# A change to a kernel

A Trainium2 kernel in Tile. Each change is traced through the code before it is run; then its result is given, and at the end why.

## The inputs

From the reference program:

~~~python
D_MODEL = 2048
BATCH = 1
SEQ = 512
DEPTH = 2
GRID_W = 64
CTX_LEN = 256
HEAD_DIM = 128
HALF_DIM = HEAD_DIM // 2
AXIS_FREQS = HEAD_DIM // 4
ROPE_THETA = 10000.0
N_HEADS_A = 8
N_KV_A = 2
N_HEADS_B = 8
N_KV_B = 2
G_A = N_HEADS_A // N_KV_A
G_B = N_HEADS_B // N_KV_B
Q_BLOCK = 128
WINDOW = 128
BAND = Q_BLOCK + 2 * WINDOW
ATTN_SCALE = HEAD_DIM ** -0.5
NEG_INF = -1e30
Q_W = (N_HEADS_A + N_HEADS_B) * HEAD_DIM
KV_A_W = N_KV_A * HEAD_DIM
KV_B_W = N_KV_B * HEAD_DIM
KV_W = 2 * KV_A_W + 2 * KV_B_W
ATTN_WIDTH = Q_W
EVEN_IN = Q_W + KV_W + ATTN_WIDTH
POOL_WIDTH = D_MODEL
POOL_SIZES = (2, 4, 8, 16)
N_POOL_GROUPS = len(POOL_SIZES)
POOL_GROUP = POOL_WIDTH // N_POOL_GROUPS
ODD_IN = 2 * POOL_WIDTH
EPS = 1e-6
N_EVEN = (DEPTH + 1) // 2
N_ODD = DEPTH // 2
DEPTH_2 = 1
SB_HEADS = D_MODEL // (2 * HEAD_DIM)
RET_HEADS = D_MODEL // (2 * HEAD_DIM)
SB_WIDTH = SB_HEADS * HEAD_DIM
RET_WIDTH = RET_HEADS * HEAD_DIM
MIX_WIDTH = SB_WIDTH + RET_WIDTH
RET_CHUNK = 128
def setup_inputs(seed=0):
    out = dict(first_inputs(seed))
    for name, value in second_inputs(seed + 1).items():
        if name != "x":
            out[name + "_2"] = value
    return out
def setup_inputs(seed=0):
    import zlib
    import numpy as np
    out = dict(_drawn_inputs(seed))
    spreads = {}
    factors = {'ev_pre_g': 2.772,
     'ev_post_g': 3.002,
     'ev_q_norm': 8.0,
     'ev_k_norm': 8.0,
     'ev_sink': 8.0,
     'od_post_g': 3.659,
     'norm_gain_2': 4.48,
     'sb_q_gain_2': 8.0,
     'sb_k_gain_2': 8.0,
     'ret_norm_gain_2': 8.0}
    for name, (base, spread) in spreads.items():
        noise = np.random.default_rng([zlib.crc32(name.encode()), seed]).standard_normal(out[name].shape)
        drawn = base * np.exp(spread * noise) if base else spread * noise
        out[name] = __import__('jax').numpy.asarray(drawn.astype(out[name].dtype))
    for name, factor in factors.items():
        out[name] = (out[name] * factor).astype(out[name].dtype)
    return out
~~~

## The kernel

This version passes the check below. Parts that the changes do not touch are left out, as marked.

~~~python
import heapq
from contextlib import ExitStack
import numpy as np
import concourse.bass as bass
import concourse.tile as tile
from concourse import mybir
from concourse._compat import with_exitstack
F32 = mybir.dt.float32
F32R = mybir.dt.float32r
AF = mybir.ActivationFunctionType
ALU = mybir.AluOpType
AX = mybir.AxisListType
PSUM = bass.MemoryType.PSUM
DRAM = bass.MemoryType.DRAM
D = 2048
T = 512
CT = 256
HD = 128
KT = D // 128
# ... lines 20 to 29 left out
    off = 0
# ... lines 31 to 73 left out
        self.now = 0
# ... lines 75 to 77 left out
        self.rate = 0.0
        self.credit = 0.0
    def at(self, dt, fn):
        self.n += 1
        heapq.heappush(self.q, (self.now + dt, self.n, fn))
    def tick(self):
        self.now += 1
        while self.q and self.q[0][0] <= self.now:
            heapq.heappop(self.q)[2]()
        if self.bg is not None:
            self.credit += self.rate
            while self.credit >= 1:
                self.credit -= 1
                if next(self.bg, None) is None:
                    break
# ... lines 93 to 98 left out
def kernel_body(ctx: ExitStack, tc: tile.TileContext, a):
    nc = tc.nc
    act, dve, pool_e, pe, sp = nc.scalar, nc.vector, nc.gpsimd, nc.tensor, nc.sync
    ctx.enter_context(tc.manual_schedule())
    nc.scalar.preload_act_table_set("natural_log_exp_and_others")
    gp = ctx.enter_context(tc.tile_pool(name="gp", bufs=1))
    wp = ctx.enter_context(tc.tile_pool(name="wp", bufs=3))
    lp = ctx.enter_context(tc.tile_pool(name="lp", bufs=3))
    pp = ctx.enter_context(tc.tile_pool(name="pp", bufs=1, space=PSUM))
    dp = ctx.enter_context(tc.tile_pool(name="dp", bufs=1, space=DRAM))
    g0 = pp.tile([128, 512], F32, name="g0")
    g1 = pp.tile([128, 512], F32, name="g1")
    bs = pp.tile([128, 1024], F32, name="bs")
    bt = pp.tile([128, 1024], F32, name="bt")
    bo = pp.tile([128, 512], F32, name="bo")
    bm = pp.tile([128, 512], F32, name="bm")
    S0, S1, T0, T1 = bs[:, 0:512], bs[:, 512:1024], bt[:, 0:512], bt[:, 512:1024]
    GB = [g0, g1]
    xd = dp.tile([KT, 128, T], F32, name="xd")
    yd = dp.tile([KT, 128, T], F32, name="yd")
    hhi = gp.tile([128, KT, T], F32R, name="hhi")
    hlo = [None] * KT
    vt = gp.tile([128, 384], F32, name="vt")
    cst = gp.tile([128, 706], F32, name="cst")
    ones = gp.tile([128, 128], F32, name="ones")
# ... lines 124 to 126 left out
    modv = gp.tile([128, 7, KT], F32, name="modv")
# ... lines 128 to 133 left out
    ident = cv("ident")
    tk = Ticker()
    def copy_a(out, in_):
        act.activation(out, in_, AF.Copy)
    def sub(out, x, y):
        dve.tensor_tensor(out=out, in0=x, in1=y, op=ALU.subtract)
    def add(out, x, y):
        dve.tensor_tensor(out=out, in0=x, in1=y, op=ALU.add)
    def mul(out, x, y):
        dve.tensor_tensor(out=out, in0=x, in1=y, op=ALU.mult)
    def split(src, hi, lo):
        copy_a(hi, src)
        sub(lo, src, hi)
    def mm3(out, ahi, alo, bhi, blo, start, stop):
        pe.matmul(out, lhsT=ahi, rhs=bhi, start=start, stop=False)
        pe.matmul(out, lhsT=ahi, rhs=blo, start=False, stop=False)
        pe.matmul(out, lhsT=alo, rhs=bhi, start=False, stop=stop)
    def rsqrt_mean(out, in_, n):
        act.activation(out, in_, AF.Ln, bias=eps_c, scale=1.0 / n)
        act.activation(out, out, AF.Exp, scale=-0.5)
    def silu_to(out, src, t1, t2):
        act.activation(t1, src, AF.Abs)
        act.activation(t1, t1, AF.Exp, scale=-1.0)
        act.activation(t1, t1, AF.Ln, bias=one_c)
        dve.scalar_tensor_tensor(out=t2, in0=src, scalar=0.0, in1=t1, op0=ALU.min, op1=ALU.subtract)
        act.activation(t2, t2, AF.Exp)
# ... lines 160 to 166 stand in the diff
            pcs, off = [], 0
# ... lines 168 to 216 stand in the diff
    kvw = ev_w[:, D:D + 1024]
    L1 = []
    def l1(kind, i):
        c0 = {"q": 0, "z": D + 1024, "kA": D, "vA": D + 256, "kB": D + 512, "vB": D + 768}[kind] + 128 * i
        L1.append((kind, i, c0))
# ... lines 222 to 240 left out
    spec_outer(1, [(kvw, 0, 1024)])
    for _, _, c0 in L1:
# ... lines 243 to 249 stand in the diff
    spec_wout(ev_o)
    spec_outer(1, [(od_w, 0, 512), (od_w, D, 384)])
    for j in L2:
# ... lines 253 to 255 left out
        else:
            c0 = 128 * j[1] + (D if j[0] == "z" else 0)
# ... lines 258 to 265 left out
    def kinner(bank, done):
        for c in range(2):
            hi, lo = feed.take()
# ... lines 269 to 277 left out
    def kouter(nk, width, items, pre):
        for c in range(KT // nk):
            hi, lo = feed.take()
            for kk in range(nk):
                k = c * nk + kk
                pre(k)
                for bank, off in items:
                    s = slice(kk * width + off, kk * width + off + 128)
                    mm3(bank, hi[:, s], lo[:, s], hhi[:, k, :], hlo[k], k == 0, k == KT - 1)
                tk.tick()
    st = ExitStack()
    sg = st.enter_context(tc.tile_pool(name="sg", bufs=1))
# ... lines 290 to 292 left out
    def vload(i, r, src, n, dst=None):
        sp.dma_start(out=vrow[r:r + n, i, :] if dst is None else vrow[r:r + n, i, dst[0]:dst[1]], in_=src)
    r16 = lambda v: v.rearrange("(r c) -> r c", c=128)
    vload(0, 0, r16(a["c"][0]), 16)
    vload(0, 16, r16(a["c_ctx"]), 16)
    vload(0, 32, r16(a["c_2"][0]), 16)
# ... lines 299 to 309 stand in the diff
    vload(1, 0, r16(a["od_mod_b"][0]), 48)
    vload(1, 48, r16(a["b_ada_2"][0]), 48)
# ... lines 312 to 334 left out
    def vcol(i, r, n=1):
        return vt[:, 128 * i + r:128 * i + r + n]
    csil = sg.tile([128, KT, 32], F32, name="csil")
    s1 = sg.tile([128, 48], F32, name="s1")
    s2 = sg.tile([128, 48], F32, name="s2")
    silu_to(sil, vt[:, 0:48], s1, s2)
    dve.memset(csil, 0.0)
    dve.tensor_copy(csil[:, :, 0], sil[:, 0:16])
    dve.tensor_copy(csil[:, :, 1], sil[:, 16:32])
    chi = sg.tile([128, KT, CT], F32R, name="chi")
# ... lines 345 to 384 stand in the diff
        for hf in range(2):
            s = ss.tile([128, 8, 256], F32, tag="slab", name="slab")
            for v in range(2):
                c0 = v * D + 128 * kb
                sp.dma_start(
                    out=s[:, :, 128 * v:128 * v + 128],
                    in_=modw[hf * 1024:(hf + 1) * 1024, c0:c0 + 128].rearrange("(k p) c -> p k c", p=128),
# ... lines 392 to 397 stand in the diff
    def start_gemv(kb):
        hs = slabs.pop(kb)
        for kt in range(16):
            j = kt % 4
# ... lines 402 to 410 left out
    def start_h(kb):
        ev = st2.pop(kb)
        for v in range(2):
            pe.matmul(bm[:, 256 + 2 * v:258 + 2 * v], lhsT=ev[:, 128 * v:128 * v + 128], rhs=cv("sel"), start=True, stop=True)
        ab = sg.tile([128, 4], F32, tag="ab", name="ab", bufs=2)
        dve.tensor_scalar(out=ab[:, 0:2], in0=bm[:, 256:258], scalar1=vcol(0, 48 + kb), scalar2=None, op0=ALU.add)
        dve.tensor_scalar(out=ab[:, 2:4], in0=bm[:, 258:260], scalar1=vcol(0, 64 + kb), scalar2=1.0, op0=ALU.add, op1=ALU.add)
# ... lines 418 to 424 stand in the diff
        hi, lo = feed.take()
        for bank, off in ((g0, 0), (g1, 128), (bo, 256)):
            mm3(bank, hi[:, off:off + 128], lo[:, off:off + 128], hhi[:, k, :], hlo[k], k == 0, k == 15)
# ... lines 428 to 440 stand in the diff
    MODS = {
        "ev_gate": (modw, 2 * D, 0, vcol(0, 48 + 32, 16)),
        "od_shift": (od_mw, 0, 0, vcol(1, 0, 16)),
        "od_scale": (od_mw, D, 0, vcol(1, 16, 16)),
        "od_gate": (od_mw, 2 * D, 0, vcol(1, 32, 16)),
# ... lines 446 to 449 left out
    done_mods = set()
    def mod_stream():
        jobs = [(n, ch, kt) for n in MODI for ch in range(4) for kt in range(16)]
        tiles = {}
# ... lines 454 to 532 stand in the diff
        if norm:
            s = pool.tile([128, T], F32, tag="t3", name="t3")
            act.activation(s, bank, AF.Square)
        mul(t1, bank, cos)
        mul(t2[0:64, :], bank[64:128, :], sin[0:64, :])
        mul(t2[64:128, :], bank[0:64, :], sin[64:128, :])
        if not norm:
            add(t1, t1, t2)
            finish(t1)
            return
        pool_e.tensor_tensor(out=t1, in0=t1, in1=t2, op=ALU.add)
        def later():
            pe.matmul(bm, lhsT=ones, rhs=s, start=True, stop=True)
# ... lines 546 to 552 stand in the diff
    cosg = ap.tile([128, T], F32, name="cosg")
    sing = ap.tile([128, T], F32, name="sing")
    def load_const(t, n):
        o, w = CONSTS[n]
        sp.dma_start(out=t, in_=a["consts"][:, o:o + w])
    def gain_tables(r, rs):
        load_const(cosg, "cos1")
        load_const(sing, "sin1")
        if r is not None:
# ... lines 562 to 569 stand in the diff
            ap.tile([128, T + CT], F32R, tag="khi", name="khi", bufs=2),
            ap.tile([128, T + CT], F32R, tag="klo", name="klo", bufs=2),
# ... lines 572 to 576 left out
    def k_done(h):
        def fin(t):
            if h < 2:
                split(t, kvt[h][0][:, 0:T], kvt[h][1][:, 0:T])
# ... lines 581 to 588 stand in the diff
                pe.transpose(bm[:, 128 * j:128 * j + 128], t[:, 128 * j:128 * j + 128], ident)
            b3 = bm[:, :].rearrange("p (s d) -> p s d", d=128)
            if h < 2:
# ... lines 592 to 604 stand in the diff
        for h in range(2):
            act.activation(jk[:, 0:128], ba[:, 128 * h:128 * h + 128], AF.Square, accum_out=ssk[:, 2 * t + h:2 * t + h + 1])
    rsqrt_mean(ssk, ssk, HD)
    for t in range(2):
        ba, bb = (S0, S1) if t == 0 else (T0, T1)
        kcs = tp.tile([128, 768], F32, tag="p", name="kcs")
        for h in range(4):
# ... lines 612 to 616 left out
            kc[t, h] = kt_
        for h in range(4):
            v = (ba if h < 2 else bb)[:, 256 + 128 * (h % 2):384 + 128 * (h % 2)]
            if h < 2:
# ... lines 621 to 641 stand in the diff
        t2 = pool.tile([128, T], F32, tag="t2", name="t2")
        o = pool.tile([128, T], F32, tag="zs", name="zs")
        silu_to(o, bank, t1, t2)
        zs[h] = o
    qt = {}
    def q_done(h, bank):
        def fin(t):
            qh = ap.tile([128, T], F32R, tag="qh", name="qh", bufs=2)
            ql = ap.tile([128, T], F32R, tag="ql", name="ql", bufs=2)
            split(t, qh, ql)
            qt[h] = (qh, ql)
# ... lines 653 to 657 left out
    def attn(h):
# ... lines 659 to 666 left out
        def scores(j):
# ... lines 668 to 680 left out
            sv = bs[:, n0:768]
# ... lines 682 to 697 left out
        def trans(j):
            p, n0 = pexp.pop(j)
            hf = j // 2
            if j % 2 == 0:
                pts[hf] = (
                    tp.tile([128, 6, 256], F32R, tag="pth", name="pth", bufs=1),
                    tp.tile([128, 6, 256], F32R, tag="ptl", name="ptl", bufs=1),
                )
            ph, pl = pts[hf]
            nb_ = (768 - n0) // 128
            for i in range(nb_):
                pe.transpose(bt[:, 128 * i:128 * i + 128], p[:, n0 + 128 * i:n0 + 128 * i + 128], ident)
            qs = slice(128 * (j % 2), 128 * (j % 2) + 128)
            base = blocks(j)[0] - (0 if isA else hf)
            nx = len(blocks(j))
            tv = bt[:, 0:128 * nb_].rearrange("p (s q) -> p s q", q=128)
            if isA:
                segs = [(0, 6, 0)]
            else:
                segs = [(0, nx, base), (nx, nx + 2, 3)] if base + nx != 3 else [(0, nx + 2, base)]
            for s0, s1_, d0 in segs:
                n = s1_ - s0
                split(tv[:, s0:s1_, :], ph[:, d0:d0 + n, qs], pl[:, d0:d0 + n, qs])
        def pv(hf):
            ph, pl = pts.pop(hf)
            vhi, vlo = kvt[kv][2], kvt[kv][3]
            o = bo[:, 256 * hf:256 * hf + 256]
            if isA:
                todo = [(i, i, 0, 256) for i in range(6)]
            else:
                todo = [(4, 3, 0, 256), (5, 4, 0, 256)]
                for s in range(hf, hf + 3):
                    js = [j for j in (2 * hf, 2 * hf + 1) if s in blocks(j)]
                    c0 = 128 * (js[0] - 2 * hf)
                    todo.append((s, s - hf, c0, c0 + 128 * len(js)))
            for n, (vi, sl, c0, c1) in enumerate(todo):
# ... lines 734 to 750 stand in the diff
        split(vraw[h], kvt[h][2], kvt[h][3])
    tk.rate = 1.0
    for n, (kind, i, c0) in enumerate(L1):
        def done(bank, kind=kind, i=i):
# ... lines 755 to 758 left out
            elif kind == "kB":
                rope_prep(bank, cosg, sing, tp, False, k_done(2 + i))
            else:
                v_done(i + (2 if kind == "vB" else 0), bank)
# ... lines 763 to 769 stand in the diff
        wout_kouter(banks)
        lay[0] += 1
# ... lines 772 to 774 left out
        wl = ws.enter_context(tc.tile_pool(name=f"wo{layer}", bufs=1))
        ot = wl.tile([128, KT, T], F32, name="ot") if layer < 3 else None
        xs_ = wl.tile([128, KT, T], F32, name="xs") if layer < 3 else None
        xl = {}
        accs = {}
        def load_x(m):
# ... lines 781 to 793 stand in the diff
            if layer == 1:
                t = xl.pop(m)
                b = [S0, S1][m % 2]
# ... lines 797 to 804 left out
        def evac(m, bank):
# ... lines 806 to 809 left out
            def tmp(n):
                return wl.tile([128, T], F32, tag=n if m else "a" + n, name=n, bufs=1)
# ... lines 812 to 824 left out
        def evac3(m, bank):
# ... lines 826 to 832 left out
            def later():
# ... lines 834 to 838 left out
                if m >= KT - 4:
                    sp.dma_start(out=a["out"][0, :, 128 * m:128 * m + 128].rearrange("(s p) f -> p s f", p=128),
                                 in_=ob[:, :, c:c + 128])
                elif m % 4 == 3:
                    sp.dma_start(out=a["out"][0, :, 128 * (m - 3):128 * m + 128].rearrange("(s p) f -> p s f", p=128), in_=ob)
# ... lines 844 to 850 stand in the diff
            ev(m, b)
        for m in range(3, KT):
# ... lines 853 to 867 left out
        add(t, t, T1)
        rsqrt_mean(nb_, t, D)
        sh, scn = ("od_shift", "od_scale") if layer == 1 else ("ad_shift", "ad_scale")
        def make_h(k):
# ... lines 872 to 879 stand in the diff
            if "dbg" in a:
                sp.dma_start(out=a["dbg"][3 + layer, k], in_=x_)
            mul(v, x_, nb_)
            act.activation(v, v, AF.Identity, bias=mcol(sh, k), scale=mcol(scn, k))
            split(v, hhi[:, k, :], hlo[k])
# ... lines 885 to 891 stand in the diff
    kouter7([(g0, 0), (g1, 128), (S0, 256), (S1, 384), (T0, 512), (T1, 640), (bo, 768)], mk)
    tk.drain()
    ws.close()
    st = ExitStack()
# ... lines 896 to 901 stand in the diff
        if m % 4 == 0:
            plt[g] = (ap.tile([128, 4, T], F32R, tag="plh", name="plh", bufs=2), ap.tile([128, 4, T], F32R, tag="pll", name="pll", bufs=2))
        up = tp.tile([128, T + 16], F32, tag="up", name="up")
# ... lines 905 to 907 left out
        cur = up
        lo, hi = 0, T + 16
        step = 1
        ww = 2
        while ww <= w:
# ... lines 913 to 919 left out
            cur, lo, hi = nx, lo2, hi2
# ... lines 921 to 933 left out
    def z2_done(m, bank):
        t1 = tp.tile([128, T], F32, tag="t1", name="t1")
        t2 = tp.tile([128, T], F32, tag="t2", name="t2")
        o = tp.tile([128, T], F32, tag="zs", name="zs", bufs=5)
# ... lines 938 to 944 left out
    for n, j in enumerate(L2):
        bank = GB[n % 2]
        if j[0] == "p":
            g, i = j[1], j[2]
            if i % 2 == 0:
                wcur = feed.take()
            hi, lo = (w_[:, :].rearrange("p (k c) -> p k c", c=256) for w_ in wcur)
            c = slice(128 * (i % 2), 128 * (i % 2) + 128)
            ph, pl = plt[g]
# ... lines 954 to 960 stand in the diff
        elif j[0] == "u":
            kinner(bank, lambda b, m=j[1]: u_done(m, b))
        else:
            kinner(bank, lambda b, m=j[1]: z2_done(m, b))
    need("od_gate")
    ws, mk = wout([S0, S1, T1], 2, st.close)
    tk.rate = 1.0
    kouter7([(g0, 0), (S0, 128), (g1, 256), (S1, 384), (T0, 512), (T1, 640), (bo, 768)], mk)
    tk.drain()
    ws.close()
    st = ExitStack()
    ap = st.enter_context(tc.tile_pool(name="ap3", bufs=1))
    tp = st.enter_context(tc.tile_pool(name="tp3", bufs=2))
# ... lines 974 to 987 left out
    zs = {}
    def qk_done(nm, h, bank):
        def fin(t):
            hi = ap.tile([128, T], F32R, tag=nm + "h", name=nm + "h", bufs=2)
            lo = ap.tile([128, T], F32R, tag=nm + "l", name=nm + "l", bufs=2)
            split(t, hi, lo)
            qk[nm, h] = (hi, lo)
# ... lines 995 to 997 left out
        s = tp.tile([128, T], F32, tag="t3", name="t3")
        act.activation(s, bank, AF.Square)
        g = gq if nm == "q" else vcol(2, 43)
        def later():
            pe.matmul(bm, lhsT=ones, rhs=s, start=True, stop=True)
            rsqrt_mean(s, bm, HD)
# ... lines 1004 to 1010 stand in the diff
        def later():
            for j in range(4):
                pe.transpose(bm[:, 128 * j:128 * j + 128], t[:, 128 * j:128 * j + 128], ident)
            b3 = bm[:, :].rearrange("p (s d) -> p s d", d=128)
            vh = ap.tile([128, 4, 128], F32R, tag="vh", name="vh", bufs=2)
            vl = ap.tile([128, 4, 128], F32R, tag="vl", name="vl", bufs=2)
            if h >= 8:
                mu = tp.tile([128, 4], F32, tag="mu", name="mu")
                vc = tp.tile([128, 4, 128], F32, tag="t2", name="t2")
                dve.reduce_sum(out=mu, in_=b3, axis=AX.X)
                dve.tensor_scalar(out=mu, in0=mu, scalar1=1.0 / HD, scalar2=None, op0=ALU.mult)
                sub(vc, b3, mu[:, :].unsqueeze(2).to_broadcast([128, 4, 128]))
# ... lines 1023 to 1029 stand in the diff
        kh, kl = qk.pop(("k", h))
        for i in range(4):
            s = slice(128 * i, 128 * i + 128)
            mm3(PS[i], kh[:, s], kl[:, s], qh[:, 128 * i:T], ql[:, 128 * i:T], True, True)
# ... lines 1034 to 1044 left out
    def sb_attn(h):
        d = {}
        def one():
# ... lines 1048 to 1060 left out
        def two():
# ... lines 1062 to 1071 left out
            for ps, c0, c1 in RNG:
                dve.tensor_tensor(out=zl[:, c0:c1], in0=zl[:, c0:c1], in1=ps, op=ALU.subtract)
                act.activation(zl[:, c0:c1], zl[:, c0:c1], AF.Exp)
            mask(zl)
            wh, wl_ = hl()
            split(zl, wh, wl_)
# ... lines 1078 to 1084 stand in the diff
        tk.at(6, two)
        tk.at(10, three)
    def ret_attn(h):
        d = {}
        def one():
            qk_scores(h)
            lg = float(np.log1p(-np.exp2(-5.0 - (h - 8))))
            dk = ap.tile([128, T], F32, tag="dk", name="dk", bufs=1)
            act.activation(dk, rel, AF.Exp, scale=lg)
# ... lines 1094 to 1100 left out
        def two():
            pv3(h, d["wh"], d["wl"])
            s = tp.tile([128, T], F32, tag="t3", name="t3")
            act.activation(s, bo, AF.Square)
            d["s"] = s
        def three():
# ... lines 1107 to 1113 stand in the diff
        tk.at(2, one)
        tk.at(5, two)
        tk.at(7, three)
    def done3(n, h, b):
        if n == "z":
            z_done(h, b, tp)
        elif n == "v":
            v3_done(h, b)
        else:
            qk_done(n, h, b)
    done3("q", 0, g0)
    done3("k", 0, g1)
    tk.tick()
    done3("q", 1, S0)
    done3("k", 1, S1)
    tk.tick()
    done3("z", 0, bo)
    v_hold = tp.tile([128, T], F32, tag="vhold", name="vhold", bufs=1)
    copy_a(v_hold, T1)
    v3_done(0, T0)
    for n, (nm, h) in enumerate(L3):
        if n == 2:
            v3_done(1, v_hold)
        kinner(GB[n % 2], lambda b, nm=nm, h=h: done3(nm, h, b))
    need("ad_gate")
    wout([g0, g1, T1], 3, st.close)
_INS = ["x", "c", "ctx", "c_ctx", "ev_mod_w", "ev_mod_b", "ev_pre_g", "ev_post_g", "ev_w_in", "ev_q_norm", "ev_k_norm",
# ... lines 1141 to 1158 left out
~~~

## The check

Each version is built for the chip and then run in the instruction-level simulator with its race detector on. The run must end, and the outputs must be finite and agree with the reference within bounds. A version can fail by a data race, a semaphore race, a deadlock, NaN or inf, wrong values, a read of memory that it has not written, or a refusal by the build. The simulator fills memory that was never written with NaN and refuses most reads of bytes that still belong to an earlier tile. Tile gives a tile its slot at its first write; tiles of one tag take their slots in the order in which the code first writes them, while other ready work may be reordered; a deadlock over slots is found when the kernel is built.

## Change 1, to the kernel above

~~~diff
--- before.py
+++ after.py
@@ -160,7 +160,7 @@
         mul(out, src, t2)
     specs = []
     def spec_inner(w, c0, k0, nk=8, nc_=128):
-        specs.append((nk * nc_, [(nk, nc_, 0, w[k0 * 128:(k0 + nk) * 128, c0:c0 + nc_])]))
+        specs.append((nk * nc_, [(nk, nc_, 0, w[k0 * 128:(k0 + nk) * 128, c0:c0 + nc_])], None))
     def spec_outer(nk, pieces):
         wtot = sum(n for _, _, n in pieces)
         for k0 in range(0, KT, nk):
@@ -168,49 +168,78 @@
             for w, c0, n in pieces:
                 pcs.append((nk, wtot, off, w[k0 * 128:(k0 + nk) * 128, c0:c0 + n]))
                 off += n
-            specs.append((nk * wtot, pcs))
+            specs.append((nk * wtot, pcs, None))
     class Feed:
         RAW = 4
         AHEAD = 2
         loaded = 0
-        split_n = 0
         cur = 0
         raw = {}
         tiles = {}
-        def load(self, i):
-            n, pcs = specs[i]
-            r = wp.tile([128, 1024], F32, tag="raw", name="raw", bufs=self.RAW)
-            for nk, w, off, src in pcs:
-                sp.dma_start(
-                    out=r[:, 0:nk * w].rearrange("p (k w) -> p k w", w=w)[:, :, off:off + src.shape[1]],
-                    in_=src.rearrange("(k p) c -> p k c", p=128),
-                )
-            self.raw[i] = r
+        split_done = set()
+        def load_more(self):
+            while self.loaded < len(specs):
+                i = self.loaded
+                if i >= self.RAW and i - self.RAW not in self.split_done:
+                    break
+                n, pcs, y0 = specs[i]
+                r = wp.tile([128, 1024], F32, tag="raw", name="raw", bufs=self.RAW)
+                if y0 is not None:
+                    if not (y0 in stored and y0 + 1 in stored):
+                        raise RuntimeError(f"y {y0} not stored")
+                    sp.dma_start(out=r[:, :].rearrange("p (k t) -> p k t", t=T), in_=yd[y0:y0 + 2].rearrange("k p t -> p k t"))
+                else:
+                    for nk, w, off, src in pcs:
+                        sp.dma_start(
+                            out=r[:, 0:nk * w].rearrange("p (k w) -> p k w", w=w)[:, :, off:off + src.shape[1]],
+                            in_=src.rearrange("(k p) c -> p k c", p=128),
+                        )
+                self.raw[i] = r
+                self.loaded += 1
         def do_split(self, i):
-            n = specs[i][0]
+            while i not in self.raw:
+                before = self.loaded
+                self.load_more()
+                assert self.loaded > before, i
+            n, _, y0 = specs[i]
             r = self.raw.pop(i)
-            hi = wp.tile([128, 1024], F32R, tag="whi", name="whi", bufs=self.AHEAD + 1)
-            lo = wp.tile([128, 1024], F32R, tag="wlo", name="wlo", bufs=self.AHEAD + 1)
-            split(r[:, 0:n], hi[:, 0:n], lo[:, 0:n])
-            self.tiles[i] = (hi, lo)
-        def prefetch(self):
+            if y0 is not None:
+                copy_a(hhi[:, y0:y0 + 2, :], r[:, :].rearrange("p (k t) -> p k t", t=T))
+                for j in range(2):
+                    sub(hlo[y0 + j], r[:, T * j:T * j + T], hhi[:, y0 + j, :])
+            else:
+                hi = wp.tile([128, 1024], F32R, tag="whi", name="whi", bufs=self.AHEAD + 1)
+                lo = wp.tile([128, 1024], F32R, tag="wlo", name="wlo", bufs=self.AHEAD + 1)
+                split(r[:, 0:n], hi[:, 0:n], lo[:, 0:n])
+                self.tiles[i] = (hi, lo)
+            self.split_done.add(i)
+        def prefetch(self, now):
+            n = 0
+            i = now
+            while i < len(specs) and n <= self.AHEAD:
+                if specs[i][2] is None:
+                    if i not in self.split_done:
+                        self.do_split(i)
+                    n += 1
+                i += 1
+            self.load_more()
+        def take(self):
             i = self.cur
-            lim = min(len(specs), i + self.AHEAD + 1)
-            while self.split_n < lim:
-                while self.loaded <= self.split_n:
-                    self.load(self.loaded)
-                    self.loaded += 1
-                self.do_split(self.split_n)
-                self.split_n += 1
-            while self.loaded < min(len(specs), self.split_n + self.RAW):
-                self.load(self.loaded)
-                self.loaded += 1
-        def take(self):
-            self.prefetch()
-            i = self.cur
-            self.cur += 1
+            while specs[i][2] is not None:
+                i += 1
+            self.prefetch(i)
+            self.cur = i + 1
             return self.tiles.pop(i)
+        def y_split(self, p):
+            for i in range(self.cur, len(specs)):
+                if specs[i][2] == 2 * p:
+                    self.do_split(i)
+                    return
     feed = Feed()
+    KEEP = 12
+    stored = set()
+    kept = {}
+    lay = [0]
     ev_w, od_w, w2 = a["ev_w_in"][0], a["od_w_in"][0], a["w_in_2"][0]
     ev_o, od_o, w2_o = a["ev_w_out"][0], a["od_w_out"][0], a["w_out_2"][0]
     pw = a["od_pool_w"][0]
@@ -243,7 +272,10 @@
         spec_inner(ev_w, c0, 0)
         spec_inner(ev_w, c0, 8)
     def spec_wout(w):
-        spec_outer(2, [(w, 0, 384)])
+        for p in range(KT // 2):
+            if 2 * p < KEEP:
+                specs.append((2 * T, None, 2 * p))
+            specs.append((768, [(2, 384, 0, w[p * 256:(p + 1) * 256, 0:384])], None))
         for m in range(3, KT):
             spec_inner(w, 128 * m, 0)
             spec_inner(w, 128 * m, 8)
@@ -299,11 +331,12 @@
     vload(0, 48, r16(a["ev_mod_b"][0]), 48)
     vload(0, 96, r16(a["ev_pre_g"][0]), 16)
     vload(0, 112, r16(a["ev_post_g"][0]), 16)
-    srcs = [(a["x"][0], t) for t in range(4)] + [(a["ctx"][0], t) for t in range(2)]
     def load_tok(i):
-        src, t = srcs[i]
+        src, nt = (a["x"][0], 4) if i < 4 else (a["ctx"][0], 2)
+        w = D // nt
+        c0 = w * (i if i < 4 else i - 4)
         x_t = ss.tile([128, D], F32, tag="slab", name="xtok")
-        sp.dma_start(out=x_t, in_=src[t * 128:(t + 1) * 128, :])
+        sp.dma_start(out=x_t[:, :].rearrange("p (t c) -> p t c", c=w), in_=src[:, c0:c0 + w].rearrange("(t p) c -> p t c", p=128))
         return x_t
     sp.dma_start(out=cst[:, 0:706], in_=a["consts"][:, 0:706])
     toks = {i: load_tok(i) for i in range(4)}
@@ -345,40 +378,39 @@
     clo = [None] * KT
     xn = [gp.tile([128, T], F32, tag=f"hl{k}", name=f"xn{k}") for k in range(KT)]
     cn = [sg.tile([128, CT], F32, tag=f"cl{k}", name=f"cn{k}") for k in range(KT)]
-    sq = sg.tile([128, 12], F32, name="sq")
-    rs = sg.tile([128, 6], F32, name="rs")
+    sqx = sg.tile([128, 4, 4], F32, name="sqx")
+    sqc = sg.tile([128, 2, 2], F32, name="sqc")
+    rs = sg.tile([128, 4], F32, name="rs")
     rbc = sg.tile([128, T + CT], F32, name="rbc")
-    def sums(i):
-        for hf in range(2):
-            act.activation(bs, toks[i][:, 1024 * hf:1024 * hf + 1024], AF.Square, accum_out=sq[:, 2 * i + hf:2 * i + hf + 1])
-    def bcast(i0, i1, bank, c0):
-        n = i1 - i0
-        sv = sq[:, 2 * i0:2 * i1].rearrange("p (i t) -> p i t", t=2)
-        add(rs[:, i0:i1], sv[:, :, 0], sv[:, :, 1])
-        rsqrt_mean(rs[:, i0:i1], rs[:, i0:i1], D)
+    def bcast(sq, n, bank, c0):
+        dve.reduce_sum(out=rs[:, 0:n], in_=sq, axis=AX.X)
+        rsqrt_mean(rs[:, 0:n], rs[:, 0:n], D)
         dg = sg.tile([128, 4, 128], F32, tag="dg", name="dg")
-        for i in range(i0, i1):
-            dve.tensor_scalar(out=dg[:, i - i0, :], in0=ident, scalar1=rs[:, i:i + 1], scalar2=None, op0=ALU.mult)
+        for i in range(n):
+            dve.tensor_scalar(out=dg[:, i, :], in0=ident, scalar1=rs[:, i:i + 1], scalar2=None, op0=ALU.mult)
         pe.matmul(bank[:, 0:128 * n], lhsT=ones, rhs=dg[:, 0:n, :], start=True, stop=True)
-        dve.tensor_copy(rbc[:, c0:c0 + 128 * n], bank[:, 0:128 * n])
-    for i in range(4):
-        sums(i)
-    bcast(0, 4, T0, 0)
-    tbanks = [g0, g1, bo, T1]
-    for k in range(KT):
-        b = tbanks[k % 4]
-        for i in range(4):
-            pe.transpose(b[:, 128 * i:128 * i + 128], toks[i][:, 128 * k:128 * k + 128], ident)
-        mul(xn[k], b, rbc[:, 0:T])
-    for i in (4, 5):
-        toks[i] = load_tok(i)
-        sums(i)
-    bcast(4, 6, T0, T)
-    for k in range(KT):
-        b = tbanks[k % 4]
-        for i in range(2):
-            pe.transpose(b[:, 128 * i:128 * i + 128], toks[4 + i][:, 128 * k:128 * k + 128], ident)
-        mul(cn[k], b[:, 0:CT], rbc[:, T:T + CT])
+        copy_a(rbc[:, c0:c0 + 128 * n], bank[:, 0:128 * n])
+    tbanks = [g0, g1, bo, T1, S0, S1]
+    nbk = 0
+    for i in range(6):
+        nt = 4 if i < 4 else 2
+        w = D // nt
+        x_t = toks.pop(i)
+        sq = (sqx if i < 4 else sqc)[:, :, i if i < 4 else i - 4]
+        for t in range(nt):
+            act.activation(bt[:, 0:w] if w > 512 else T0, x_t[:, w * t:w * t + w], AF.Square, accum_out=sq[:, t:t + 1])
+        for j in range(w // 128):
+            k = (w // 128) * (i if i < 4 else i - 4) + j
+            b = tbanks[nbk % 6] if i < 4 else [g0, g1, bo, S0, S1][nbk % 5]
+            nbk += 1
+            for t in range(nt):
+                pe.transpose(b[:, 128 * t:128 * t + 128], x_t[:, w * t + 128 * j:w * t + 128 * j + 128], ident)
+            dve.tensor_copy(xn[k] if i < 4 else cn[k], b[:, 0:128 * nt])
+        if i + 4 < 6:
+            toks[i + 4] = load_tok(i + 4)
+        if i == 3:
+            bcast(sqx, 4, bm, 0)
+    bcast(sqc, 2, bm, T)
     modw = a["ev_mod_w"][0]
     def load_slab(kb):
         hs = []
@@ -392,6 +424,7 @@
                 )
             hs.append(s)
         return hs
+    feed.load_more()
     slabs = {0: load_slab(0)}
     slabs[1] = load_slab(1)
     st2 = {}
@@ -418,7 +451,8 @@
         dve.tensor_scalar(out=ab[:, 2:4], in0=ab[:, 2:4], scalar1=vcol(0, 96 + kb), scalar2=None, op0=ALU.mult)
         for src, hi, lo, n, v, pl, tag in ((xn, hhi, hlo, T, 0, gp, "hl"), (cn, chi, clo, CT, 1, sg, "cl")):
             t = sg.tile([128, T], F32, tag="ht", name="ht", bufs=2)
-            act.activation(t[:, 0:n], src[kb], AF.Identity, bias=ab[:, v:v + 1], scale=ab[:, 2 + v:3 + v])
+            mul(t[:, 0:n], src[kb], rbc[:, (0 if v == 0 else T):(T if v == 0 else T + CT)])
+            act.activation(t[:, 0:n], t[:, 0:n], AF.Identity, bias=ab[:, v:v + 1], scale=ab[:, 2 + v:3 + v])
             lo[kb] = pl.tile([128, n], F32R, tag=f"{tag}{kb}", name=f"{tag}{kb}")
             split(t[:, 0:n], hi[:, kb, :], lo[kb])
     def start_mm(k):
@@ -428,13 +462,12 @@
         for bank, tt, off in ((S0, 0, 0), (S1, 0, 512), (T0, 1, 0), (T1, 1, 512)):
             s = slice(128 * tt, 128 * tt + 128)
             mm3(bank, chi[:, k, s], clo[k][:, s], hi[:, off:off + 512], lo[:, off:off + 512], k == 0, k == 15)
-    for kb in range(KT + 2):
+    for kb in range(KT + 1):
         if kb < KT:
             start_gemv(kb)
-        if kb >= 2:
-            start_mm(kb - 2)
-        if kb < KT:
             start_h(kb)
+        if kb >= 1:
+            start_mm(kb - 1)
     st.close()
     MODI = {"ev_gate": 0, "od_shift": 1, "od_scale": 2, "od_gate": 3, "ad_shift": 4, "ad_scale": 5, "ad_gate": 6}
     od_mw, ad_mw = a["od_mod_w"][0], a["w_ada_2"][0]
@@ -454,79 +487,102 @@
         def load(i):
             n, ch, kt = jobs[i]
             w, c0, _, _ = MODS[n]
-            s = lp.tile([128, 512], F32, tag="ms", name="ms", bufs=2)
+            s = lp.tile([128, 512], F32, tag="ms", name="ms", bufs=4)
             sp.dma_start(out=s, in_=w[kt * 128:(kt + 1) * 128, c0 + 512 * ch:c0 + 512 * ch + 512])
             tiles[i] = s
-        load(0)
+        def fin1(n, ch, acc):
+            for j in range(4):
+                pe.matmul(bm[32 * j:32 * j + 32, 0:128], lhsT=ones[:, 0:32], rhs=acc[:, 128 * j:128 * j + 128], start=True, stop=True)
+            me = lp.tile([128, 128], F32, tag="mev", name="mev", bufs=1)
+            dve.tensor_copy(me, bm[:, 0:128])
+            return me
+        def fin2(n, ch, me):
+            bias = MODS[n][3]
+            pe.transpose(bm[:, 128:256], me, ident)
+            add(modv[:, MODI[n], 4 * ch:4 * ch + 4], bm[:, 128:256].rearrange("p (j r) -> p j r", r=32)[:, :, 0],
+                bias[:, 4 * ch:4 * ch + 4])
+            if ch == 3:
+                mv = modv[:, MODI[n], :]
+                if n == "ev_gate":
+                    mul(mv, mv, vcol(0, 112, 16))
+                elif n == "od_gate":
+                    mul(mv, mv, vcol(1, 112, 16))
+                elif n == "od_scale":
+                    dve.scalar_tensor_tensor(out=mv, in0=mv, scalar=1.0, in1=vcol(1, 96, 16), op0=ALU.add, op1=ALU.mult)
+                elif n == "ad_scale":
+                    dve.scalar_tensor_tensor(out=mv, in0=mv, scalar=1.0, in1=vcol(2, 16, 16), op0=ALU.add, op1=ALU.mult)
+                done_mods.add(n)
+        PRE = 3
+        for i in range(PRE):
+            load(i)
+        pend = None
         for i, (n, ch, kt) in enumerate(jobs):
-            if i + 1 < len(jobs):
-                load(i + 1)
+            if i + PRE < len(jobs):
+                load(i + PRE)
             s = tiles.pop(i)
             w, c0, so, bias = MODS[n]
             sc = sil[:, so + kt:so + kt + 1]
             if kt == 0:
-                acc = lp.tile([128, 512], F32, tag="macc", name="macc", bufs=1)
+                acc = lp.tile([128, 512], F32, tag="macc", name="macc", bufs=2)
                 dve.tensor_scalar(out=acc, in0=s, scalar1=sc, scalar2=None, op0=ALU.mult)
             else:
                 dve.scalar_tensor_tensor(out=acc, in0=s, scalar=sc, in1=acc, op0=ALU.mult, op1=ALU.add)
+            if pend is not None and kt == 5:
+                pend = (pend[0], pend[1], fin1(*pend))
+            if pend is not None and kt == 8:
+                fin2(*pend)
+                pend = None
+            if kt == 15:
+                pend = (n, ch, acc)
             yield True
-            if kt == 15:
-                for j in range(4):
-                    pe.matmul(bm[32 * j:32 * j + 32, 0:128], lhsT=ones[:, 0:32], rhs=acc[:, 128 * j:128 * j + 128], start=True, stop=True)
-                me = lp.tile([128, 128], F32, tag="mev", name="mev", bufs=1)
-                dve.tensor_copy(me, bm[:, 0:128])
-                yield True
-                pe.transpose(bm[:, 128:256], me, ident)
-                add(modv[:, MODI[n], 4 * ch:4 * ch + 4], bm[:, 128:256].rearrange("p (j r) -> p j r", r=32)[:, :, 0],
-                    bias[:, 4 * ch:4 * ch + 4])
-                if ch == 3:
-                    mv = modv[:, MODI[n], :]
-                    if n == "ev_gate":
-                        mul(mv, mv, vcol(0, 112, 16))
-                    elif n == "od_gate":
-                        mul(mv, mv, vcol(1, 112, 16))
-                    elif n == "od_scale":
-                        dve.scalar_tensor_tensor(out=mv, in0=mv, scalar=1.0, in1=vcol(1, 96, 16), op0=ALU.add, op1=ALU.mult)
-                    elif n == "ad_scale":
-                        dve.scalar_tensor_tensor(out=mv, in0=mv, scalar=1.0, in1=vcol(2, 16, 16), op0=ALU.add, op1=ALU.mult)
-                    done_mods.add(n)
-                yield True
+        me = fin1(*pend)
+        yield True
+        fin2(pend[0], pend[1], me)
+        yield True
     tk.bg = mod_stream()
     def need(*names):
         while not all(n in done_mods for n in names):
             next(tk.bg)
     def mcol(n, m):
         return modv[:, MODI[n], m:m + 1]
-    stored = set()
-    lay = [0]
     def store_y(k, yt):
+        if k >= KEEP:
+            kept[k] = yt
+            return
         sp.dma_start(out=yd[k], in_=yt)
         if "dbg" in a:
             sp.dma_start(out=a["dbg"][lay[0], k], in_=yt)
         stored.add(k)
     def wout_kouter(banks):
-        yl = {}
-        def load(k):
-            assert k in stored, k
-            t = lp.tile([128, T], F32, tag="yl", name="yl", bufs=2)
-            sp.dma_start(out=t, in_=yd[k])
-            yl[k] = t
-        def sp_(k):
-            if k < KT:
-                t = yl.pop(k)
-                split(t, hhi[:, k, :], hlo[k])
-        load(0), load(1)
-        sp_(0)
-        load(2)
-        sp_(1)
-        def pre(k):
-            if k + 3 < KT:
-                load(k + 3)
-            sp_(k + 2)
         rate, tk.rate = tk.rate, 0.0
-        kouter(2, 384, [(b, 128 * i) for i, b in enumerate(banks)], pre)
+        items = [(b, 128 * i) for i, b in enumerate(banks)]
+        def ysplit(k):
+            if k >= KT:
+                return
+            if k < KEEP:
+                if k % 2 == 0:
+                    feed.y_split(k // 2)
+            else:
+                split(kept.pop(k), hhi[:, k, :], hlo[k])
+        for k in range(4):
+            ysplit(k)
+        for p in range(KT // 2):
+            hi, lo = feed.take()
+            for kk in range(2):
+                k = 2 * p + kk
+                for bank, off in items:
+                    s = slice(kk * 384 + off, kk * 384 + off + 128)
+                    mm3(bank, hi[:, s], lo[:, s], hhi[:, k, :], hlo[k], k == 0, k == KT - 1)
+                tk.tick()
+            ysplit(2 * p + 4)
+            ysplit(2 * p + 5)
         tk.rate = rate
         stored.clear()
+    ytags = [None]
+    def y_tile(k):
+        if k >= KEEP:
+            return ap.tile([128, T], F32, tag=ytags[0][k - KEEP], name="yk", bufs=1)
+        return tp.tile([128, T], F32, tag="y", name="y", bufs=1)
     def rope_prep(bank, cos, sin, pool, norm, finish):
         t1 = pool.tile([128, T], F32, tag="t1", name="t1")
         t2 = pool.tile([128, T], F32, tag="t2", name="t2")
@@ -546,7 +602,7 @@
             rsqrt_mean(s, bm, HD)
             mul(t1, t1, s)
             finish(t1)
-        tk.at(1, later)
+        tk.at(2, later)
     st = ExitStack()
     ap = st.enter_context(tc.tile_pool(name="ap", bufs=1))
     tp = st.enter_context(tc.tile_pool(name="tp", bufs=2))
@@ -562,8 +618,8 @@
             dve.tensor_scalar(out=cosg, in0=cosg, scalar1=vcol(2, r), scalar2=None, op0=ALU.mult)
             dve.tensor_scalar(out=sing, in0=sing, scalar1=vcol(2, rs), scalar2=None, op0=ALU.mult)
     gain_tables(41, 45)
-    kraw = {h: ap.tile([128, T + CT], F32, name=f"kraw{h}") for h in (2, 3)}
-    vraw = {h: ap.tile([128, 6, 128], F32, name=f"vraw{h}") for h in (2, 3)}
+    kraw = {h: ap.tile([128, T + CT], F32, tag=f"kraw{h}", name=f"kraw{h}") for h in (2, 3)}
+    vraw = {h: ap.tile([128, 6, 128], F32, tag=f"vraw{h}", name=f"vraw{h}") for h in (2, 3)}
     kvt = {}
     def kv_alloc(h):
         kvt[h] = [
@@ -581,8 +637,8 @@
             else:
                 copy_a(kraw[h][:, 0:T], t)
         return fin
-    def v_done(h, bank):
-        t = tp.tile([128, T], F32, tag="t1", name="t1")
+    def v_done(h, bank, tag="t1"):
+        t = tp.tile([128, T], F32, tag=tag, name="t1")
         copy_a(t, bank)
         def later():
             for j in range(4):
@@ -592,13 +648,12 @@
                 split(b3, kvt[h][2][:, 0:4, :], kvt[h][3][:, 0:4, :])
             else:
                 copy_a(vraw[h][:, 0:4, :], b3)
-        tk.at(1, later)
+        tk.at(2, later)
     rope_prep(g0, cosg, sing, tp, True, k_done(0))
     rope_prep(g1, cosg, sing, tp, True, k_done(1))
-    tk.tick()
-    v_done(0, bo)
+    v_done(0, bo, "zs")
     ssk = ap.tile([128, 4], F32, name="ssk")
-    jk = tp.tile([128, T], F32, tag="t3", name="jk")
+    jk = tp.tile([128, T], F32, tag="y", name="jk", bufs=1)
     kc = {}
     for t in range(2):
         ba, bb = (S0, S1) if t == 0 else (T0, T1)
@@ -621,21 +676,22 @@
                 split(v, kvt[h][2][:, 4 + t, :], kvt[h][3][:, 4 + t, :])
             else:
                 copy_a(vraw[h][:, 4 + t, :], v)
-    def ctx_k():
-        for h in range(4):
-            b = S0 if h < 2 else S1
-            for t in range(2):
-                o = 256 * (h % 2) + 128 * t
-                pe.transpose(b[:, o:o + 128], kc[t, h], ident)
-            s = b[:, 256 * (h % 2):256 * (h % 2) + 256]
-            if h < 2:
-                kg = tp.tile([128, T], F32, tag="t3", name="t3")
-                dve.tensor_scalar(out=kg[:, 0:256], in0=s, scalar1=vcol(2, 41), scalar2=None, op0=ALU.mult)
-                split(kg[:, 0:256], kvt[h][0][:, T:T + CT], kvt[h][1][:, T:T + CT])
-            else:
-                copy_a(kraw[h][:, T:T + CT], s)
-    tk.at(2, ctx_k)
-    tk.at(3, lambda: gain_tables(40, 44))
+    def ctx_k(h):
+        b = S0 if h < 2 else S1
+        for t in range(2):
+            o = 256 * (h % 2) + 128 * t
+            pe.transpose(b[:, o:o + 128], kc[t, h], ident)
+        v = b[:, 256 * (h % 2):256 * (h % 2) + 256]
+        if h < 2:
+            kg = tp.tile([128, T], F32, tag="t3", name="t3")
+            dve.tensor_scalar(out=kg[:, 0:256], in0=v, scalar1=vcol(2, 41), scalar2=None, op0=ALU.mult)
+            split(kg[:, 0:256], kvt[h][0][:, T:T + CT], kvt[h][1][:, T:T + CT])
+        else:
+            copy_a(kraw[h][:, T:T + CT], v)
+    for h in range(4):
+        tk.at(2 + h, lambda h=h: ctx_k(h))
+    tk.at(1, lambda: gain_tables(40, 44))
+    ytags[0] = ["kraw2", "vraw2", "kraw3", "vraw3"]
     zs = {}
     def z_done(h, bank, pool):
         t1 = pool.tile([128, T], F32, tag="t3", name="t3")
@@ -734,17 +790,19 @@
                 mm3_t = (o[:, c0:c1], vhi[:, vi, :], vlo[:, vi, :], ph[:, sl, c0:c1], pl[:, sl, c0:c1])
                 mm3(*mm3_t, n == 0, n == len(todo) - 1)
         def fin():
-            y = tp.tile([128, T], F32, tag="y", name="y", bufs=1)
+            y = y_tile(h)
             mul(y, bo, zs.pop(h))
             store_y(h, y)
         b0 = 3
         tk.at(b0, lambda: scores(0))
-        tk.at(b0 + 2, lambda: (scores(1), trans(0)))
-        tk.at(b0 + 4, lambda: (scores(2), trans(1)))
-        tk.at(b0 + 5, lambda: pv(0))
-        tk.at(b0 + 6, lambda: (scores(3), trans(2)))
-        tk.at(b0 + 8, lambda: trans(3))
-        tk.at(b0 + 9, lambda: (pv(1), fin()))
+        tk.at(b0 + 2, lambda: scores(1))
+        tk.at(b0 + 3, lambda: trans(0))
+        tk.at(b0 + 4, lambda: scores(2))
+        tk.at(b0 + 5, lambda: trans(1))
+        tk.at(b0 + 6, lambda: scores(3))
+        tk.at(b0 + 7, lambda: (pv(0), trans(2)))
+        tk.at(b0 + 9, lambda: trans(3))
+        tk.at(b0 + 11, lambda: (pv(1), fin()))
     def kv_switch(h):
         kv_alloc(h)
         split(kraw[h], kvt[h][0], kvt[h][1])
@@ -763,7 +821,7 @@
             if kind == "q" and i == 7:
                 tk.at(2, lambda: gain_tables(None, None))
             if kind == "kB":
-                tk.at(3, lambda: kv_switch(2 + i))
+                tk.at(6, lambda: kv_switch(2 + i))
         kinner(GB[n % 2], done)
     need("ev_gate")
     def wout(banks, layer, close):
@@ -781,13 +839,13 @@
             if m >= KT:
                 return
             if layer == 1:
-                t = lp.tile([128, 4, 128], F32, tag="yl", name="yl", bufs=2)
+                t = wl.tile([128, 4, 128], F32, tag="yl", name="yl", bufs=2)
                 sp.dma_start(out=t, in_=a["x"][0, :, 128 * m:128 * m + 128].rearrange("(s p) c -> p s c", p=128))
                 xl[m] = t
             elif layer == 2:
                 sp.dma_start(out=xs_[:, m, :], in_=xd[m])
             else:
-                t = lp.tile([128, T], F32, tag="yl", name="yl", bufs=2)
+                t = wl.tile([128, T], F32, tag="yl", name="yl", bufs=2)
                 sp.dma_start(out=t, in_=xd[m])
                 xl[m] = t
         def x_ready(m):
@@ -844,7 +902,7 @@
             if m == KT - 1:
                 later()
             else:
-                tk.at(1, later)
+                tk.at(2, later)
         ev = evac if layer < 3 else evac3
         load_x(0), load_x(1)
         for m, b in enumerate(banks):
@@ -872,8 +930,8 @@
             if k >= KT:
                 return
             x_ = xs_[:, k, :]
-            u = wl.tile([128, T], F32, tag="s1", name="u", bufs=1)
-            v = wl.tile([128, T], F32, tag="s2", name="v", bufs=1)
+            u = wl.tile([128, T], F32, tag=["s1", "s3"][k % 2], name="u", bufs=1)
+            v = wl.tile([128, T], F32, tag=["s2", "s4"][k % 2], name="v", bufs=1)
             mul(u, ot[:, k, :], rb)
             add(x_, x_, u)
             sp.dma_start(out=xd[k], in_=x_)
@@ -885,7 +943,9 @@
         return ws, make_h
     def kouter7(items, mk):
         mk(0), mk(1)
+        rate, tk.rate = tk.rate, 0.0
         kouter(1, 896, items, lambda k: mk(k + 2))
+        tk.rate = rate
     tk.rate = 1.0
     ws, mk = wout([g0, g1, bm], 1, st.close)
     tk.rate = 1.35
@@ -896,6 +956,7 @@
     ap = st.enter_context(tc.tile_pool(name="ap2", bufs=1))
     tp = st.enter_context(tc.tile_pool(name="tp2", bufs=2))
     plt = {}
+    ytags[0] = ["yk0", "yk1", "yk2", "yk3"]
     def u_done(m, bank):
         g = m // 4
         w = POOLS[g]
@@ -954,7 +1015,7 @@
             for k in range(4):
                 mm3(bank, hi[:, k, c], lo[:, k, c], ph[:, k, :], pl[:, k, :], k == 0, k == 3)
             m = 4 * g + i
-            y = tp.tile([128, T], F32, tag="y", name="y", bufs=1)
+            y = y_tile(m)
             dve.scalar_tensor_tensor(out=y, in0=bank, scalar=vcol(2, m), in1=zs2.pop(m), op0=ALU.mult, op1=ALU.mult)
             store_y(m, y)
             tk.tick()
@@ -1004,7 +1065,7 @@
             t = tp.tile([128, T], F32, tag="t1", name="t1")
             dve.scalar_tensor_tensor(out=t, in0=bank, scalar=g, in1=s, op0=ALU.mult, op1=ALU.mult)
             fin(t)
-        tk.at(1, later)
+        tk.at(2, later)
     def v3_done(h, bank):
         t = tp.tile([128, T], F32, tag="t1", name="t1")
         copy_a(t, bank)
@@ -1023,7 +1084,7 @@
                 b3 = vc
             split(b3, vh, vl)
             vv[h] = (vh, vl)
-        tk.at(1, later)
+        tk.at(2, later)
         (sb_attn if h < 8 else ret_attn)(h)
     def qk_scores(h):
         qh, ql = qk.pop(("q", h))
@@ -1078,7 +1139,7 @@
             d.update(wh=wh, wl=wl_)
         def three():
             pv3(h, d["wh"], d["wl"])
-            y = tp.tile([128, T], F32, tag="y", name="y", bufs=1)
+            y = y_tile(h)
             mul(y, bo, zs.pop(h))
             store_y(h, y)
         tk.at(2, one)
@@ -1107,7 +1168,7 @@
             s = d["s"]
             pe.matmul(bm, lhsT=ones, rhs=s, start=True, stop=True)
             rsqrt_mean(s, bm, HD)
-            y = tp.tile([128, T], F32, tag="y", name="y", bufs=1)
+            y = y_tile(h)
             dve.scalar_tensor_tensor(out=y, in0=bo, scalar=vcol(2, 32 + h - 8), in1=s, op0=ALU.mult, op1=ALU.mult)
             mul(y, y, zs.pop(h))
             store_y(h, y)
~~~

### Trace

1. The diff in order.
 - Feed: specs gain a third field `y0`. `load_more` gates raw slots (tag raw, 4 bufs) on `split_done`, and y pairs now load from `yd` through raw.
 - `spec_wout`: y specs for p = 0..5 are interleaved with 768-wide weight specs.
 - Start: `load_tok` takes column slabs; there are new tiles `sqx` and `sqc`; banks S0 and S1 join; the scaling by `rbc` moves into `start_h`; `start_mm` lags by one.
 - `mod_stream`: ms has 4 bufs, macc 2, and fin1/fin2 on bm run later.
 - y 12..15 stay in SBUF through `kept` and `y_tile`. `wout_kouter` is rewritten.
 - `rope_prep`, `v_done`, `qk_done`, `v3_done` and one evacuation: `tk.at(1, later)` becomes `tk.at(2, later)`.
 - Layer 1: one `tk.tick()` is removed, `v_done(0, bo, "zs")`, jk moves from t3 to y, and `ctx_k` is split per head.
 - attn ticks are respaced, `kv_switch` moves to 6, yl moves into wl, `make_h` alternates tags, and `kouter7` runs at rate 0.

2. Start arithmetic. For i<4, w=512 and x_t holds 4 token blocks of 512 columns; k=4i+j covers 0..15. For i=4,5, w=1024, k=8(i-4)+j covers 0..15. `sqx[:, t, i]` receives 16 accumulator outputs, and `reduce_sum` over X gives one sum per token block t in `rs[:, 0:4]`. Every element is written before it is read. The context squares dump 1024 columns into bt (T0 and T1), and the context transposes use g0, g1, bo, S0, S1, so T1 is not shared. VectorE and ScalarE may access PSUM, as the Trainium skill's PSUM page states.

3. Is `rbc` ready at `start_h`? `bcast(sqx, 4, bm, 0)` writes 0..511 and `bcast(sqc, 2, bm, T)` writes 512..767, both before the loop. `mul(t, src[kb], rbc...)` reads xn before `lo[kb]` takes tag `hl{kb}`. `start_mm(kb-1)` follows `start_h(kb-1)` by one trip. This is closed.

4. Feed slots. Let N be the first y spec of a wout. Its order is N=y0, N+1=w0, N+2=y2, N+3=w1, up to N+11=w5, N+12=w6, N+13=w7. The take at N-1 splits N-1, N+1 and N+3. Then N+4 waits for N to be split. `ysplit(0)` and `ysplit(2)` split N and N+2; take p=0 moves to N+1, splits N+5, and loads N+4..N+7. Middle trip p=3: N+7, N+9 and N+11 are split and loads reach N+13. Last y: `ysplit(10)` after p=3 pops N+10, loaded at p=2. At p=5 `cur` is N+10, skipped to N+11. Each raw tile is written after its predecessor's split is issued, so the feed has no cycle.

5. Are y 12..15 present when `kept.pop(k)` runs? `ysplit(14)` and `ysplit(15)` run after p=5, which is 12 ticks into `wout_kouter`. The layer 1 `fin` is at b0+11 = 14 ticks after `attn(15)`. At least two ticks must fall between `attn(15)` and the wout. The order of L1 and the ticks inside `kinner` are left out, so this stays open and cannot be decided. In layer 3 `three` comes at 7 or 10 ticks, which fits 12.

6. Kept tiles reuse kraw2, vraw2, kraw3 and vraw3 (768 floats each, y needs 512). Their last reads are the splits in `kv_switch(2)` and `kv_switch(3)`, which precede the scores of the heads that need those keys. `wout_kouter` is the first printed line of `wout`, and the new wl pool opens after it. The kept reads are therefore issued first.

7. attn: `pv(0)` precedes `trans(2)` in one lambda, so the single pth slot passes on in order there. Across heads, `pv(1)` at +14 must precede the next `trans(0)` at +6 plus the head spacing; the spacing rests on left-out lines.

8. mod_stream: load i+3 with four ms slots holds jobs i..i+3. macc has two bufs and fin1 reads acc at kt 5 of the next job group. `need` drives it to `done_mods`. This is closed.

9. Now the delay of `later` from 1 to 2 ticks. `at` pushes `self.now + dt`; `tick` increments and runs what is due. Which tiles stay live over the second tick? Layer 1 start: `rope_prep(g0)` and `rope_prep(g1)` each take t1 and t3 in tp (bufs=2), both held until `later`. The next user, `v_done(0, bo, "zs")`, avoids t1, and jk avoids t3. No third tile of those tags is printed before the first kinner ticks.

10. The same question for layer 3. `tp3` has bufs=2. `qk_done` writes `s` with tag "t3" by `act.activation(s, bank, AF.Square)`, and only `later` reads it: matmul, then `rsqrt_mean(s, bm, HD)` on ScalarE, then the VectorE product.
 - now=0: `done3("q", 0, g0)` takes t3 slot 0, `later` due at 2. `done3("k", 0, g1)` takes slot 1, due at 2.
 - `tk.tick()`: now=1. Before the change both `later` calls ran here. Now neither is due.
 - `done3("q", 1, S0)`: a third t3 tile is first written. Both slots have readers that the code has not yet issued.
 - `done3("k", 1, S1)`: a fourth.
 - `tk.tick()`: now=2, and only now are q0's and k0's readers issued.

11. Does anything close it? Lines 995 to 997 are left out of `qk_done`, but heads 0 and 1 belong to the normalised half, whose code follows. The third Square waits for slot 0. Slot 0 frees after q0's `rsqrt_mean`, whose Ln and Exp stand behind that Square on ScalarE. The Trainium skill's PSUM page says that the ScalarE queue is strict FIFO, so in code order the Square waits on work queued behind it. With the code as written, only moving the later Ln and Exp ahead of the Square would break the circle. The kernel enters `tc.manual_schedule()`, which points to code order being kept, though the printed lines do not prove it.

12. The rest of the delay: q1 and k1 are due at 3, `one` of head 0 at 4, so S0 and S1 are read before the scores overwrite them. GB banks alternate, so a two-tick delay is harmless if a kinner holds several ticks.

13. Weighing. Feed, start and kept tiles hold as printed. The layer 3 prologue puts four t3 tiles into two slots before any reader is issued, on every run. The forecast is a slot deadlock found at the build. The remaining doubt is reordering by the scheduler, and behind it the unseen tick count of step 5.

Verdict before the run: it deadlocks (chance of passing: 36 in 100).

### Result

The version deadlocked.

~~~text
DeadlockException: Deadlock detected!
Tile t3_13907 (needed by I-13908, InstActivation from kernel.py::1060) is waiting for a slot of tag 't3' (without tag= or offset=, a tile's tag is its name) of pool 'tp3' (bufs=2); all of that tag's slots are held by t3_13900, t3_13902.
Tile raw_13949 (needed by I-13950, InstDMACopy from kernel.py::193) is waiting for a slot of tag 'raw' (without tag= or offset=, a tile's tag is its name) of pool 'wp' (bufs=4); all of that tag's slots are held by raw_13763, raw_13799, raw_13835, raw_13862.
If the tiles on a line above must be live at the same time, raise bufs= for their tag or give some of them another tag.
  line 1216, in kernel: with tile.TileContext(nc) as tc:
~~~

## Trying a fix

Step 10 found it: `t3_13907` is likely the Square of `done3("q", 1, S0)`, and `t3_13900` and `t3_13902` those of q0 and k0. `raw_13949` is likely only held up behind it. Each pair in the prologue needs two ticks, before `z_done` takes t3 too.

~~~diff
--- before.py
+++ after.py
@@ -1186,6 +1186,8 @@
     done3("k", 0, g1)
     tk.tick()
+    tk.tick()
     done3("q", 1, S0)
     done3("k", 1, S1)
+    tk.tick()
     tk.tick()
     done3("z", 0, bo)
~~~

With two ticks after each pair, both `later` calls are issued before the next t3 tile is written, so at most two t3 tiles wait for readers. The delay of 2 stays, and no space is added. The two extra ticks also advance `mod_stream`, which shares only bm. The risk is a fault hidden behind this one: the tick count of `kinner` and the tags inside `sb_attn` are not printed. A pass is the likelier outcome. Chance of passing: 76 in 100.

The patched version passed the check.

The run confirms that two ticks per pair close the slot fault for the check; the patched version was not run on a chip. It cures the fault and keeps the delay of 2, giving up the start of q1 and k1 before q0's and k0's readers. The second added tick was not tested alone. "shares only bm" is false: `mod_stream` also reads `ones` and `ident`, as the closures do.

## Why change 1 failed

A slot passes on after its tile's last reader, and a reader that a closure issues counts from the place where the closure runs. The rule comes from the code and the message together. Counted back from the hunk at +1065, `kernel.py::1060` is `act.activation(s, bank, AF.Square)` in `qk_done`. Before the change, the single `tk.tick()` between the pairs matched the delay of `tk.at(1, later)`, so the readers of one pair were issued before the next pair's first writes.

On a chip. The build stops while the instructions are being ordered, so no program exists and nothing reaches a chip.

The trace in hindsight. Step 10 decided it.

Step 4, "The take at N-1 splits N-1, N+1 and N+3": the earlier takes had split N-1 and N+1, so only N+3 is new. Step 11, "Slot 0 frees after q0's `rsqrt_mean`": the last reader is the VectorE product in `later`, as step 10 itself had it. That product needs the Exp on ScalarE, so the circle still stands.

Step 11 guessed that code order is kept; the message bears this out. Step 9 spoke of printed lines only, and step 12 left the ticks of `kinner` open. The tick doubt of step 5 and the head spacing of step 7 rested on left-out lines; the patched version keeps the printed code of both, and its pass settles them for the check.

To carry over. When a deferred reader is moved later by a tick, go through every call site, the hand-written prologue included, and count at each first write of a tile of its tag the earlier tiles that still wait for a reader not yet issued. If they already fill `bufs`, and those readers need work that stands behind that write in an engine's order, the slots deadlock.
